# A change to a kernel

A Trainium2 kernel in raw Bass. Each change is traced through the code before it is run; then its result is given, and at the end why.

## The inputs

From the reference program:

~~~python
D_MODEL = 1024
BATCH = 1
SEQ = 256
DEPTH = 2
GRID_W = 64
CTX_LEN = 256
BRANCH_WIDTH = D_MODEL // 2
N_BRANCH = 3
HEAD_DIM = 64
NA_HEADS = BRANCH_WIDTH // HEAD_DIM
NA_KH_MAX = 8
NA_KW = 16
ROPE_THETA = 10000.0
NEG_INF = -1e30
POOL_WINDOWS = (2, 4, 8, 16)
POOL_GROUPS = len(POOL_WINDOWS)
POOL_GROUP_DIM = BRANCH_WIDTH // POOL_GROUPS
HY_ORDER = 2
HY_SHORT = 3
HY_EMB_DIM = 33
HY_FILTER_HIDDEN = 64
HY_MIN_DECAY = math.log(1e-2) / 0.3
HY_MAX_DECAY = math.log(1e-2) / 1.5
N_EXPERTS = 16
N_GROUPS = 4
EXPERTS_PER_GROUP = N_EXPERTS // N_GROUPS
TOP_K = 2
EXPERT_FF = D_MODEL // 2
N_MOD = 6
RMS_EPS = 1e-6
POOL_OFF = 3 * BRANCH_WIDTH
HY_OFF = POOL_OFF + BRANCH_WIDTH
GATE_OFF = HY_OFF + (HY_ORDER + 1) * BRANCH_WIDTH
IN_WIDTH = GATE_OFF + N_BRANCH * D_MODEL
kernel_name = 'hybrid_natten_pool_hyena_moe_dit'
~~~

The reference program's inputs, by name, type and shape:

~~~text
x: float32 [1, 256, 1024]
c: float32 [1, 1024]
ctx: float32 [1, 256, 1024]
c_ctx: float32 [1024]
norm1_g: float32 [2, 1024]
norm2_g: float32 [2, 1024]
w_mod: float32 [2, 1024, 6144]
b_mod: float32 [2, 6144]
w_in: float32 [2, 1024, 6656]
rpb: float32 [2, 8, 15, 31]
pool_w: float32 [2, 4, 128, 128]
pool_scale: float32 [2, 512]
hy_short_w: float32 [2, 3, 1536]
hy_short_b: float32 [2, 1536]
hy_w1: float32 [2, 33, 64]
hy_b1: float32 [2, 64]
hy_freq: float32 [2, 64]
hy_w2: float32 [2, 64, 64]
hy_b2: float32 [2, 64]
hy_w3: float32 [2, 64, 2048]
hy_skip: float32 [2, 2, 512]
w_branch: float32 [2, 3, 512, 1024]
w_out: float32 [2, 1024, 1024]
w_router: float32 [1024, 16]
router_bias: float32 [16]
w_gate_e: float32 [2, 16, 1024, 512]
w_up_e: float32 [2, 16, 1024, 512]
w_down_e: float32 [2, 16, 512, 1024]
final_g: float32 [1024]
~~~

## The kernel

This version passes the check below. Parts that the changes do not touch are left out, as marked.

~~~python
from contextlib import ExitStack
import concourse.bass as bass
from concourse import mybir
P = 128
D = 1024
DK = D // P
SEQ = 256
CTX = 256
NT = SEQ + CTX
DEPTH = 2
BW = D // 2
BK = BW // P
# ... lines 13 to 16 left out
E_N = 16
# ... lines 18 to 32 left out
AX = mybir.AxisListType
RS = 3
# ... lines 35 to 42 left out
MERGE_C = 18
OUT_C = 4
EXP_C = 6 * E_N
# ... lines 46 to 52 stand in the diff
C_TAP = C_PS + BK
C_SB = C_TAP + NTAP * 12
C_SKIP = C_SB + 12
# ... lines 56 to 64 left out
def build(nc, a, out):
    ctx = ExitStack()
    with ctx:
        def sb(name, shape, dt=F32):
            return ctx.enter_context(nc.sbuf_tensor(name, shape, dt))
        def sem(name):
            return ctx.enter_context(nc.semaphore(name))
        def sems(name, n=DEPTH):
            return [sem(f"{name}{i}") for i in range(n)]
        def both(name):
            return [sem(name)] * DEPTH
# ... lines 76 to 81 left out
        slot_tok = [nc.dram_tensor(f"slot_tok{l}", [E_N * NT, 1], F32).ap() for l in range(DEPTH)]
# ... lines 83 to 88 left out
        dft_f = sb("dft_f", [P, 2, 512])
        dft_i = sb("dft_i", [P, 4, SEQ])
        square = sb("square", [P, 4, P])
        ident, perm, tri, ones = (square[:, i, :] for i in range(4))
        earlier = sb("earlier", [P, 16])
        edge = sb("edge", [P, BK, 16])
        nyq = sb("nyq", [P, 2])
        sel2 = sb("sel2", [P, 2])
# ... lines 97 to 102 stand in the diff
        poolw = sb("poolw", [P, BK, P])
        rbias = sb("rbias", [P, E_N])
        mods = sb("mods", [P, MOD_T, 2])
        gs = sb("gs", [P, 2, DK, 2])
        half_gate = sb("half_gate", [P, DK, 2])
        small = sb("small", [P, 16])
        MIX = 22528
        mix = sb("mix", [P, MIX])
        def area(o, n):
            assert o + n <= MIX
            return mix[:, o:o + n]
# ... lines 114 to 151 left out
        wrt = area(17472, DK * E_N).rearrange("p (k e) -> p k e", k=DK)
# ... lines 153 to 155 left out
        pT_s = area(10240, 3072).rearrange("p (i k t) -> p i k t", i=2, k=6)
        gate_t = work[:, 0:1024].rearrange("p (i t) -> p i t", i=2)
        mtmp = work[:, 1024:1536]
# ... lines 159 to 164 stand in the diff
        didx = sb("didx", [P, 2, 4], U32)
        cnt_u = sb("cnt_u", [P, 1], U32)
        wsel = sb("wsel", [P, 2, 4])
        zero_ids = area(6272, 64)
        hg = area(8192, 2048).rearrange("p (i d) -> p i d", i=2)
# ... lines 170 to 173 left out
        yb = area(15360, 2048).rearrange("p (i d) -> p i d", i=2)
        over_w = [area(0, 4096), area(17408, 4096)]
        over_idx = sb("over_idx", [P, 1], U32)
        xraw = [[area(17408, 2048), area(19456, 2048), area((0, 2048)[l], 2048)] + [ring[:, i] for i in range(RS)]
                for l in range(DEPTH)]
        w_flat = [t[:].rearrange("p a k n -> p (a k n)") for t in (w_hi, w_lo)]
        h_flat = [t[:].rearrange("p k t -> p (k t)") for t in (h_hi, h_lo)]
# ... lines 181 to 186 stand in the diff
        s_ld = sem("constants_loaded")
        s_ldl = sems("layer_params_loaded")
        ring_full = [sem(f"ring_full{i}") for i in range(RS)]
        ring_used = sem("ring_used")
        w_h = sem("weight_half_leading")
        w_l = sem("weight_half_split")
        w_u = sem("weight_half_used")
        h_h = sem("operand_leading")
        h_l = sem("operand_split")
        dve_c = sem("dve_chain")
        act_c = sem("act_chain")
        s_ce = sem("c_exp")
        s_cs = sem("c_silu")
# ... lines 200 to 206 left out
        n_sq = sem("norm_squares")
        n_mm = sem("norm_sums")
        n_a = sem("norm_mean")
        n_s = sem("norm_root")
        n_x = sem("norm_scaled")
        n_h = sem("norm_modulated")
        j_pe = sems("proj_products")
        j_c = sems("conv_centre")
        j_d = sems("proj_taken_dve")
        j_a = sems("proj_taken_act")
        pw_pe = both("pool_products")
        pw_a = both("pool_scaled")
        y_tp = sems("z_transposed")
        y_zt = sems("z_rows_ready")
        y_f = sems("spectrum_ready")
        y_m = sems("spectra_multiplied")
        y_i = sems("inverse_ready")
        y_z = sems("z_updated")
# ... lines 225 to 227 left out
        b_ld = [sems("bias_loaded", 2)] * DEPTH
        b_fix = sems("bias_masked")
        a_sc = sems("scores_ready")
        a_mx = sems("score_max_ready")
        a_ex = sems("exp_ready")
        a_nm = sems("probs_ready")
        a_tr = sems("probs_transposed")
        a_ev = sems("probsT_ready")
        a_pv = sems("attention_out")
        a_o = sems("attention_taken")
        g_pe = sems("merge_products")
        g_t = sems("gate_tanh")
        g_d = sems("merge_taken")
        o_pe = both("out_products")
        o_d = sems("residual_added")
# ... lines 243 to 259 stand in the diff
        x_hd = both("expert_in_dve")
# ... lines 261 to 268 stand in the diff
        x_hid = both("hidden_ready")
# ... lines 270 to 277 stand in the diff
        v_g = sems("over_gathered")
        v_pe = sems("over_products")
        v_mm = sems("over_weights_done")
        v_a = sems("over_tanh")
        v_d = sems("over_vector")
        v_s = sems("over_stored")
        v_done = sems("over_areas_free")
        v_t = sems("over_wait_taken")
        z_g = [sem(f"combine_gathered_tile{j}") for j in range(NT // P)]
# ... lines 287 to 290 left out
        e_t = sem("final_transposed")
        e_c = sem("final_copied")
        e_s = sem("output_stored")
# ... lines 294 to 347 left out
        def gate_up_chunk(l, s, i):
            n = (4, 8)[l]
            return i if s == 0 else n + (s - 1) * (n + n // 2) + i
        def down_chunk(l, s, i):
            n = (4, 8)[l]
            return gate_up_chunk(l, min(s + 1, EXP_C // (n + n // 2) - 1), n) + i if s + 1 < EXP_C // (n + n // 2) \
                else EXP_C - n // 2 + i
# ... lines 355 to 368 left out
        def _(sp):
            for dst, name in ((cc[:, 0, :], "c_cols"), (square[:], "square"), (sel2[:], "sel2"), (par[0][:], "par0"),
                              (xT[:], "x_cols")):
                sp.dma_start(dst, a[name]).then_inc(s_ld, 16)
            def slot_free(at):
                at -= RS
                if at < 0:
                    return
                for l in range(DEPTH):
# ... lines 378 to 384 stand in the diff
                if split_c[at]:
                    sp.wait_ge(w_l, halves_to[at])
                else:
                    sp.wait_ge(ring_used, direct_to[at])
            def expert_load(l, c):
# ... lines 390 to 396 stand in the diff
                    slot = c - (XS - RS)
                    ring_free(max(p for p in range(before_experts[l]) if p % RS == slot))
                elif c < 2 or l:
                    sp.wait_ge(q_lg[l], 2 * l + 1)
                else:
                    sp.wait_ge(t_st[l], 64 * l + 16 * (tcols(l) // P))
                name, e, h = expert_chunks[l][c]
                src = a[name][l, e].rearrange("(p k) n -> p (k n)", p=P)[:, h * 2048:(h + 1) * 2048]
                sp.dma_start(xraw[l][c % XS], src).then_inc(x_full[c % XS], 16)
            def tables(l):
                if l == 0:
                    for dst, name in ((dft_f[:], "dft_f"), (dft_i[:], "dft_i"), (edge[:], "edge"), (earlier[:], "earlier"),
                                      (nyq[:], "nyq"), (slot0[:], "slot0"), (tok_id[:], "tok_id"),
                                      (par[1][:], "par1"), (fin_g[:], "fin_g"), (rbias[:], "router_bias")):
                        sp.dma_start(dst, a[name]).then_inc(s_ldl[l], 16)
                else:
                    sp.wait_ge(z_x[l - 1], 16 * l)
                for dst, src in ((w3s, a["hy_w3"][l]), (decay, a["decay"]), (fz, a["filter_in"]),
                                 (fw1, a["hy_w1"][l]), (fw2, a["hy_w2"][l]),
                                 (poolw[:], a["pool_w"][l].rearrange("g c d -> c g d"))):
                    sp.dma_start(dst, src).then_inc(s_ldl[l], 16)
            for l in range(DEPTH):
                lo = before_experts[l - 1] if l else 0
                for at in range(lo, before_experts[l]):
# ... lines 421 to 433 left out
                    sp.dma_start(rview(at % RS, k), src).then_inc(ring_full[at % RS], 16)
# ... lines 435 to 438 left out
                sp.wait_ge(q_ix[l], l + 1)
                most = sp.value_load(cnt_u[0:1, 0:1], min_val=0, max_val=NT)
                sp.wait_ge(x_hd[l], 16 * l + 1)
                with sp.If(most > CAP[l]):
                    X = CAP[0] // CAP[l]
                    with sp.Fori(0, tcols(l) // CAP[l] - 1) as r:
                        with sp.Fori(0, E_N // X) as q:
# ... lines 446 to 448 left out
                            sp.wait_ge(x_y[l], 16 * l + E_N // X)
                            for x in range(X):
                                sp.wait_ge(v_done[l], b * (2 * X) + (x + 1))
                                for i in range(2):
                                    sp.dma_start(over_w[i].rearrange("p (e n) -> p e n", e=1),
                                                 gu[i][:, bass.ds(q * X + x, 1)]).then_inc(v_w[l], 16)
                            for x in range(X):
                                sp.wait_ge(v_done[l], b * (2 * X) + (X + x + 1))
                                sp.dma_start(over_w[0].rearrange("p (e n) -> p e n", e=1),
                                             dn[:, bass.ds(q * X + x, 1)]).then_inc(v_wd[l], 16)
            sp.wait_ge(e_c, 2)
            sp.dma_start(out[0, 0:P, :], htok[:, 0, :]).then_inc(e_s, 16)
            sp.wait_ge(e_c, 4)
            sp.dma_start(out[0, P:2 * P, :], htok[:, 1, :]).then_inc(e_s, 16)
            sp.wait_ge(e_s, 32)
        @block.gpsimd
        def _(pool):
            for l in range(DEPTH):
                T = tcols(l)
                nt = T // P
                def trail(q, slot, x, raw):
                    pool.wait_ge(w_h, q + 1)
                    pool.tensor_tensor(w_lo[:, slot], rview(raw, 8)[:, :, x * P:(x + 1) * P],
                                       w_hi[:, slot].bitcast(F32), ALU.subtract).then_inc(w_l, 1)
# ... lines 473 to 487 left out
                    for m in range(AHEAD, DK + AHEAD):
                        trail(n * DK + (q0 + m0 + m), m % WS, m % 2, (at_of[("merge", l, 0)] + merge_chunk(m)) % RS)
# ... lines 490 to 523 stand in the diff
                        in_offset=bass.IndirectOffsetOnAxis(ap=e, axis=0)).then_inc(done, 16)
                def store(s):
                    pool.wait_ge(x_ya[l], 16 * l + s + 1)
                    pool.wait_ge(x_yd[l], 16 * l + s + 1)
# ... lines 528 to 548 stand in the diff
                    pool.wait_ge(x_st[l][i], 128 * l + 16 * NS // 2)
                def combine(rows):
                    for j in range(nt):
                        for i in range(2):
                            pool.indirect_dma_start(
# ... lines 554 to 561 stand in the diff
                                           ).then_inc(v_t[l], 1)
                        gather(over_idx[:], hg[:, 0, :], v_g[l])
                        pool.wait_ge(v_d[l], b * 6 + 6)
                        pool.dma_start(y_rows[l][bass.ds(b * P + NS * P, P), :], yb[:, 0, :]).then_inc(v_s[l], 16)
                        pool.wait_ge(v_t[l], b + 1)
                        pool.wait_ge(v_s[l], b * 16 + 16)
                    combine(E_N * T)
# ... lines 569 to 571 left out
        def _(pe):
            mm = nc.tensor.matmul
            tp = nc.tensor.transpose
# ... lines 575 to 609 left out
            for l in range(DEPTH):
                T = tcols(l)
# ... lines 612 to 643 left out
                def filter_part(g):
                    if g == 0:
                        pe.wait_ge(s_ldl[l], 16 * (16 if l == 0 else 6))
                        mm(bank[2][0:HY_H, 0:SEQ], fw1, fz, start=True, stop=True).then_inc(f_p[l], 1)
# ... lines 648 to 844 left out
                def next_mod(g0, g1):
                    if l + 1 < DEPTH:
                        for g in range(g0, g1):
                            mod(l + 1, g)
                next_mod(0, 1)
                nt = T // P
# ... lines 851 to 855 left out
                for j in range(nt):
                    last = tp(bank[6][:, j * E_N:(j + 1) * E_N], logit[:, j * P:(j + 1) * P], ident[0:E_N, 0:E_N])
                last.then_inc(q_lg[l], 1)
                for j in range(nt):
                    if j >= 2:
                        pe.wait_ge(t_ev[l], 8 * l + 2 * (j - 1))
                    for i in range(2):
                        for k in range(4):
# ... lines 864 to 887 stand in the diff
                        pe.wait_ge(x_ha[l], 16 * l + e)
                        pe.wait_ge(x_hd[l], 16 * l + e)
                    for i in range(2):
                        for k in range(4):
                            last = tp(bank[i][:, k * P:(k + 1) * P], hg[:, e % 2, (4 * i + k) * P:(4 * i + k + 1) * P],
                                      ident)
                    last.then_inc(x_tr[l], 1)
# ... lines 895 to 901 stand in the diff
                    pe.wait_ge(x_ha[l], 16 * l + s + 1)
                    pe.wait_ge(x_hd[l], 16 * l + s + 1)
                    for w in range(2):
                        dst = bank[2 + w]
                        for h in range(2):
                            if l == 0:
                                c = gate_up_chunk(l, s, 2 * w + h)
# ... lines 909 to 914 left out
                                last.then_inc(x_u, 1)
                                continue
                            cs = [gate_up_chunk(l, s, 4 * w + 2 * h + x) for x in range(2)]
                            for c in cs:
                                landed(c)
                            for k in range(4):
                                for x, c in enumerate(cs):
# ... lines 922 to 924 left out
                                    if k == 3:
                                        last.then_inc(x_u, 1)
# ... lines 927 to 931 left out
                def down(s):
                    pe.wait_ge(x_hte[l], 32 * l + (2 - l) * (s + 1))
                    if s:
                        pe.wait_ge(x_ya[l], 16 * l + s)
                        pe.wait_ge(x_yd[l], 16 * l + s)
                    for h in range(2):
                        if l == 0:
# ... lines 939 to 946 left out
                            last.then_inc(x_u, 1)
                            continue
                        cs = [down_chunk(l, s, 2 * h + x) for x in range(2)]
                        for c in cs:
                            landed(c)
                        for k in range(2):
                            for o in range(2):
                                for x, c in enumerate(cs):
# ... lines 955 to 957 left out
                                    if k + o == 2:
                                        last.then_inc(x_u, 1)
                    pe.wait_ge(x_u, EXP_C * l + down_chunk(l, s, 2 + 2 * l - 1) + 1)
                    pe.nop().then_inc(x_y[l], 1)
                rows_t(0)
                for s in range(NS + 1):
# ... lines 964 to 969 left out
                    if s < NS:
                        hidden_t(s)
                pe.wait_ge(q_ix[l], l + 1)
                most = pe.value_load(cnt_u[0:1, 0:1], min_val=0, max_val=NT)
# ... lines 974 to 979 stand in the diff
                            for k in range(4):
                                last = tp(bank[i][:, k * P:(k + 1) * P], hg[:, 0, (4 * i + k) * P:(4 * i + k + 1) * P],
                                          ident)
                        last.then_inc(v_pe[l], 1)
                        pe.wait_ge(v_d[l], b * 6 + 2)
                        for x in range(X):
                            cols = slice(x * M, (x + 1) * M)
                            pe.nop().then_inc(v_done[l], 1)
                            pe.wait_ge(v_w[l], b * (32 * X) + (32 * x + 32))
# ... lines 989 to 993 left out
                            pe.wait_ge(v_mm[l], b * (2 * X) + (x + 1))
# ... lines 995 to 1000 left out
                        for x in range(X):
                            cols = slice(x * M, (x + 1) * M)
                            pe.nop().then_inc(v_done[l], 1)
                            pe.wait_ge(v_wd[l], b * (16 * X) + (16 * x + 16))
# ... lines 1005 to 1010 left out
                            pe.wait_ge(v_mm[l], b * (2 * X) + (X + x + 1))
                        pe.nop().then_inc(v_pe[l], 1)
                    pe.wait_ge(v_d[l], (T // CAP[l] - 1) * NS * 6)
                with pe.Else():
                    pe.nop()
                if l + 1 < DEPTH:
                    pe.wait_ge(x_ya[l], 16 * l + NS)
                    pe.wait_ge(x_yd[l], 16 * l + NS)
# ... lines 1019 to 1021 left out
                pe.wait_ge(z_f[l], 4 * l + nt)
                pe.wait_ge(x_ya[l], 16 * l + NS)
                pe.wait_ge(x_yd[l], 16 * l + NS)
# ... lines 1025 to 1037 left out
        def _(act):
            A = nc.scalar.activation
            def norm_act_root(inst, cols, nstream):
# ... lines 1041 to 1043 left out
                for k in range(DK):
                    if k >= 2:
                        act.wait_ge(n_mm, inst * DK + k - 1)
                    A(sqb[:, k % 2, 0:cols], xT[:, k, 0:cols], ACT.Square).then_inc(n_sq, 1)
                act.wait_ge(n_a, inst + 1)
                A(nrm[:, 1, 0:cols], nrm[:, 0, 0:cols], ACT.Sqrt).then_inc(n_s, 1)
            def norm_act_scale(inst, cols, nstream):
                for k in range(DK):
                    act.wait_ge(n_x, inst * DK + k + 1)
                    if inst == 4:
                        A(hT[:, k, 0:cols], hT[:, k, 0:cols], ACT.Identity, scale=fin_g[:, k:k + 1]).then_inc(n_h, 1)
# ... lines 1055 to 1061 left out
                    if w == 0:
                        act.wait_ge(n_h, inst * DK + k + 1)
                        A(h_hi[:, k, :], hT[:, k, :], ACT.Copy).then_inc(h_h, 1)
# ... lines 1065 to 1067 left out
            def mod_rows(l, g):
# ... lines 1069 to 1071 left out
                A(mrow[:, g % 2, :], mbank(l, g)[:, :], ACT.Copy).then_inc(m_ev[l], 1)
# ... lines 1073 to 1089 left out
            A(cc[:, 1, :], cc[:, 0, :], ACT.Exp, scale=-1.0).then_inc(s_ce, 1)
# ... lines 1091 to 1093 left out
            for l in range(DEPTH):
                T = tcols(l)
# ... lines 1096 to 1098 left out
                def lead(q, slot, x, raw, full):
# ... lines 1100 to 1102 left out
                    A(w_hi[:, slot], rview(raw, 8)[:, :, x * P:(x + 1) * P], ACT.Copy).then_inc(w_h, 1)
# ... lines 1104 to 1113 left out
                for g in range(12):
# ... lines 1115 to 1119 left out
                    if g in (0, 2):
                        act.wait_ge(f_d[l], 8 * l + 1 + g // 2)
                        A(fhid[0:HY_H, 1 + g // 2, :], fhid[0:HY_H, 0, :], ACT.Sin).then_inc(f_a[l], 1)
# ... lines 1123 to 1134 left out
                def take_tiles(n):
                    for g in range(done[0], done[0] + n):
# ... lines 1137 to 1143 left out
                        if g < 20:
                            A(qT[:, g - 16, 0:T], b[:, 0:T], ACT.Copy, scale=DH ** -0.5).then_inc(j_a[l], 1)
                        elif g < 24:
                            A(kT[:, g - 20, :], b[:, :], ACT.Copy).then_inc(j_a[l], 1)
                        else:
                            h, j = divmod(g - 24, 4)
                            A(vtok[:, j, h * 256:(h + 1) * 256], b[:, 0:256], ACT.Copy).then_inc(j_a[l], 1)
                    done[0] += n
                for n in range(2 * S):
                    if n:
                        act.wait_ge(y_f[l], 4 * n)
                    for j in range(2):
                        act.wait_ge(y_tp[l], 2 * n + j + 1)
                        A(zt[:, j, :], bank[4 + j][:, :], ACT.Copy).then_inc(y_zt[l], 1)
# ... lines 1158 to 1181 left out
                def attended(h):
                    act.wait_ge(a_pv[l], h + 1)
                    c, p0 = h // 2, (h % 2) * DH
                    A(qT[p0:p0 + DH, c, 0:T], bank[7][p0:p0 + DH, 0:T], ACT.Copy).then_inc(a_o[l], 1)
# ... lines 1186 to 1197 left out
                with act.Fori(0, 3) as n:
                    for m in range(DK):
# ... lines 1200 to 1204 left out
                        A(gate_t[:, m % 2, 0:T], bank[m % 2][:, 0:T], ACT.Tanh, scale=0.5).then_inc(g_t[l], 1)
                act.wait_ge(g_pe[l], 3 * 2 * DK)
                for k in range(DK):
                    act.wait_ge(g_d[l], 2 + 2 * DK + k + 1)
                    A(h_hi[:, k, 0:T], merged[:, k, 0:T], ACT.Copy).then_inc(h_h, 1)
# ... lines 1210 to 1216 left out
                nt = T // P
                act.wait_ge(q_lg[l], 2 * l + 1)
                A(logit[:, 0:T], bank[7][0:E_N, 0:T], ACT.Copy).then_inc(q_ex[l], 1)
                act.wait_ge(q_lg[l], 2 * l + 2)
                A(rt[:, 1, 0:nt * E_N], bank[6][:, 0:nt * E_N], ACT.Exp, scale=-1.0).then_inc(q_ex[l], 1)
# ... lines 1222 to 1228 left out
                def split(c):
                    act.wait_ge(x_full[c % XS], 16 * (c // XS + 1))
                    if c >= XH:
                        act.wait_ge(x_u, c - XH + 1)
                    A(xhi[c % XH], xraw[0][c % XS], ACT.Copy).then_inc(x_wh, 1)
                def splits(cs):
                    if l == 0:
                        for c in cs:
                            split(c)
                def rows_in(e):
# ... lines 1239 to 1243 left out
                    A(heT_hi[:, 0:4, :], bank[0][:, :].rearrange("p (k t) -> p k t", k=4), ACT.Copy).then_inc(x_hh, 1)
                    A(heT_hi[:, 4:8, :], bank[1][:, :].rearrange("p (k t) -> p k t", k=4), ACT.Copy).then_inc(x_ha[l], 1)
                def tanh(s):
                    act.wait_ge(x_u, EXP_C * l + gate_up_chunk(l, s, 2 * l + 1) + 1)
                    A(thb[:, s % 2, :], bank[2][:, :], ACT.Tanh, scale=0.5).then_inc(x_th[l], 1)
                def hid_in(s):
                    act.wait_ge(x_ht[l], 16 * l + s + 1)
                    A(hidT[:, 0, :, :] if l else hidT_hi, bank[4][:, :].rearrange("p (k t) -> p k t", k=4), ACT.Copy
                      ).then_inc(x_hte[l], 1)
                def y_out(s):
                    act.wait_ge(x_y[l], 16 * l + s + 1)
# ... lines 1255 to 1260 stand in the diff
                for s in range(NS + 1):
                    if s < NS:
                        splits([gate_up_chunk(0, s, 3)] + ([down_chunk(0, s - 1, 0)] if s else []))
                        tanh(s)
                        splits([down_chunk(0, s - 1, 1)] if s else [])
                    else:
                        splits([down_chunk(0, s - 1, i) for i in range(2)])
# ... lines 1268 to 1275 left out
                act.wait_ge(q_ix[l], l + 1)
                most = act.value_load(cnt_u[0:1, 0:1], min_val=0, max_val=NT)
                with act.If(most > CAP[l]):
                    with act.Fori(0, (T // CAP[l] - 1) * NS) as b:
                        act.wait_ge(v_pe[l], b * 4 + 2)
                        A(thb[:, 0, :], bank[2][:, :], ACT.Tanh, scale=0.5).then_inc(v_a[l], 1)
# ... lines 1282 to 1284 left out
                for j in range(nt):
                    act.wait_ge(z_g[j], 32 * (l + 1))
                    A(fa[:, j, :], fa[:, j, :], ACT.Copy, scale=wsel[:, 0, j:j + 1]).then_inc(z_s[l], 1)
            norm_act(4, SEQ, 1)
            for j in range(2):
                for i in range(2):
                    act.wait_ge(e_t, 2 * j + i + 1)
                    A(htok[:, j, i * 512:(i + 1) * 512], bank[2 * j + i][:, :], ACT.Copy).then_inc(e_c, 1)
        @block.vector
        def _(dve):
            V = nc.vector
            chain = [0]
            def link(ins, n=1):
                chain[0] += n
                ins.then_inc(dve_c, 1)
                dve.wait_ge(dve_c, chain[0])
# ... lines 1301 to 1349 left out
            for l in range(DEPTH):
                T = tcols(l)
# ... lines 1352 to 1489 left out
                def maxes(h):
# ... lines 1491 to 1495 left out
                    for i, (x, s) in enumerate(units):
# ... lines 1497 to 1507 left out
                        V.tensor_reduce(pstat[:, k, 0:1], b[:, 0:w], AX.X, ALU.max, negate=True).then_inc(a_mx[l], 1)
# ... lines 1509 to 1548 left out
                nt = T // P
                NE = nt * E_N
                G4 = nt * 4
                def r16(i):
                    return rt[:, i, 0:NE]
                def r4(i):
                    return rt[:, i, 0:NE].rearrange("p (g k) -> p g k", k=4)
                def r1(i):
                    return rt[:, i, 0:G4]
                def rje(i):
                    return rt[:, i, 0:NE].rearrange("p (j e) -> p j e", e=E_N)
# ... lines 1560 to 1563 left out
                def place(src, dst, view):
# ... lines 1565 to 1571 left out
                    link(V.tensor_tensor(pairs[1], pairs[1],
                                         earlier[:].rearrange("p (i j) -> p i j", i=4).unsqueeze(1)
                                         .to_broadcast([P, g, 4, 4]), ALU.mult))
                    link(V.tensor_tensor(pairs[0], pairs[0], pairs[1], ALU.add))
                    link(V.tensor_reduce(d, pairs[0], AX.X, ALU.add))
                place(r16(2), r16(3), lambda v: v.rearrange("p (g k) -> p g k", k=4))
                link(V.tensor_scalar(r16(4), r16(3), 1.5, None, ALU.is_lt))
                link(V.tensor_tensor(r16(5), r16(4), r16(2), ALU.mult))
# ... lines 1580 to 1598 stand in the diff
                link(V.tensor_reduce(rt[:, 13, 0:nt], rje(12), AX.X, ALU.max))
                link(V.tensor_reduce(rt[:, 14, 0:nt], rje(12), AX.X, ALU.add))
# ... lines 1601 to 1607 stand in the diff
                link(V.tensor_tensor(r16(16), r16(16), r16(9), ALU.mult))
                link(V.tensor_reduce(wsel[:, 1, 0:nt], rje(16), AX.X, ALU.add))
                link(V.tensor_reduce(rt[:, 17, 0:nt], rje(9), AX.X, ALU.add))
                link(V.tensor_tensor(wsel[:, 0, 0:nt], rt[:, 17, 0:nt], wsel[:, 1, 0:nt], ALU.subtract))
                def split(c):
# ... lines 1613 to 1626 stand in the diff
                        V.tensor_copy(heT[:, 0, 4:8, :], bank[1][:, :].rearrange("p (k t) -> p k t", k=4)
                                      ).then_inc(x_hd[l], 1)
                        return
                    dve.wait_ge(x_hh, e + 1)
                    V.tensor_tensor(heT_lo[:, 0:4, :], bank[0][:, :].rearrange("p (k t) -> p k t", k=4),
                                    heT_hi[:, 0:4, :].bitcast(F32), ALU.subtract)
                    dve.wait_ge(x_ha[l], e + 1)
                    V.tensor_tensor(heT_lo[:, 4:8, :], bank[1][:, :].rearrange("p (k t) -> p k t", k=4),
                                    heT_hi[:, 4:8, :].bitcast(F32), ALU.subtract).then_inc(x_hd[l], 1)
# ... lines 1636 to 1639 left out
                def hidden(s):
                    dve.wait_ge(x_th2[l], 16 * l + s + 1)
                    dve.wait_ge(x_u, EXP_C * l + gate_up_chunk(l, s, 4 * l + 3) + 1)
# ... lines 1643 to 1645 left out
                def hid_in(s):
                    if l == 0:
                        dve.wait_ge(x_hte[l], 2 * s + 1)
# ... lines 1649 to 1654 stand in the diff
                    V.tensor_copy(yb[:, s % 2, 512:1024], bank[6][:, :]).then_inc(x_yd[l], 1)
                NS = E_N * CAP[l] // P
                splits(range(XH))
                rows_in(0)
                for s in range(NS + 1):
                    if s < NS:
                        splits([gate_up_chunk(0, s, 3)] + ([down_chunk(0, s - 1, 0)] if s else []))
# ... lines 1662 to 1666 left out
                    if s + 1 < NS:
                        splits([gate_up_chunk(0, s + 1, 0)])
                        rows_in(s + 1)
                        splits([gate_up_chunk(0, s + 1, i) for i in (1, 2)])
                    if s:
                        y_out(s - 1)
                    if s < NS:
                        hid_in(s)
                most = dve.value_load(cnt_u[0:1, 0:1], min_val=0, max_val=NT)
# ... lines 1676 to 1681 stand in the diff
                        V.tensor_copy(heT[:, 0, 0:4, :], bank[0][:, :].rearrange("p (k t) -> p k t", k=4))
                        V.tensor_copy(heT[:, 0, 4:8, :], bank[1][:, :].rearrange("p (k t) -> p k t", k=4)
                                      ).then_inc(v_d[l], 1)
# ... lines 1685 to 1696 left out
                        V.tensor_copy(yb[:, 0, 512:1024], bank[6][:, :]).then_inc(v_d[l], 1)
# ... lines 1698 to 1715 left out
def shape_constants():
# ... lines 1717 to 1733 left out
    ident = np.eye(P)
# ... lines 1735 to 1740 left out
    tri = np.triu(np.ones((P, P)), 1)
# ... lines 1742 to 1753 left out
    edge = np.ones((BK, 16))
    for g in range(BK):
        w = 2 << g
        for x in range(16):
            tt = x if x < 8 else n - 16 + x
            edge[g, x] = w / (min(tt + w - w // 2, n) - max(tt - w // 2, 0))
# ... lines 1760 to 1765 stand in the diff
    fr = np.linspace(1e-4, bands - 1, bands, dtype=np.float32)
    an = np.float32(2.0 * np.pi / n) * np.arange(n, dtype=np.float32)
    z = np.concatenate([tl[:, None], np.cos(fr[None, :] * an[:, None]), -np.sin(fr[None, :] * an[:, None])], axis=-1)
# ... lines 1769 to 1815 left out
~~~

## The check

Each version is built for the chip and then run in the instruction-level simulator with its race detector on. The run must end, and the outputs must be finite and agree with the reference within bounds. A version can fail by a data race, a semaphore race, a deadlock, NaN or inf, wrong values, a read of memory that it has not written, or a refusal by the build. The simulator fills memory that was never written with NaN and refuses most reads of bytes that still belong to an earlier tile.

## Change 1, to the kernel above

~~~diff
--- before.py
+++ after.py
@@ -46,7 +46,6 @@
 CAP = [128, 64]
 XS = 6
 XH = 3
-X_DVE = 1536
 HALVES = 2 * (IN_C + 2 * MERGE_C // 3 + OUT_C)
 C_G1, C_G2, C_BMOD = 0, 8, 16
 C_PS = C_BMOD + MOD_T
@@ -97,6 +96,7 @@
         csil = sb("csil", [P, DK, 32])
         slot0 = sb("slot0", [P, DEPTH, E_N])
         tok_id = sb("tok_id", [P, 4])
+        tok_r = sb("tok_r", [P, 4, 2], F32R)
         par = [sb(f"par{l}", [P, C_N]) for l in range(DEPTH)]
         fin_g = sb("fin_g", [P, DK])
         cc = sb("cc", [P, 3, DK * 2])
@@ -159,6 +159,7 @@
         htok = area(0, 4096).rearrange("p (j d) -> p j d", j=4)
         rt = area(4096, 2048).rearrange("p (i x) -> p i x", i=32)
         logit = area(6528, 512)[0:E_N, :]
+        iota = area(5504, 128)
         wide = area(6528, 512).rearrange("p (i x) -> p i x", i=2)
         ids_f = area(6144, 128)[0:64, :]
         tidx = sb("tidx", [P, 64], U32)
@@ -181,6 +182,7 @@
         xhi, xlo = ([w_flat[i][:, 0:2048], w_flat[i][:, 2048:4096], h_flat[i][:, 0:2048]] for i in range(2))
         heT_hi, heT_lo = (h_flat[i][:, 2048:3072].rearrange("p (k t) -> p k t", k=DK) for i in range(2))
         hidT_hi, hidT_lo = (h_flat[i][:, 3072:3584].rearrange("p (k t) -> p k t", k=FK) for i in range(2))
+        one_hot = [h_flat[i][:, 3584:4096].rearrange("p (j r) -> p j r", j=4) for i in range(2)]
         fa = area(0, 4096).rearrange("p (j d) -> p j d", j=4)
         fb = area(8192, 4096).rearrange("p (j d) -> p j d", j=4)
         bank = [ctx.enter_context(nc.psum_tensor(f"bank{i}", [P, 512], F32)) for i in range(8)]
@@ -243,17 +245,16 @@
         t_pe = both("rows_transposed")
         t_ev = both("rows_copied")
         t_st = both("rows_stored")
-        q_z = both("zeros_ready")
-        q_zd = both("slot_table_cleared")
+        q_io = both("iota_loaded")
         q_lg = both("logits_ready")
         q_ex = both("logits_exp")
         q_m = both("experts_chosen")
         q_rk = both("ranks_ready")
         q_ix = both("slots_ready")
-        q_sc = both("slots_scattered")
-        q_tb = both("slot_table_loaded")
-        q_tt = both("slot_table_transposed")
+        q_oh = both("slot_one_hot_ready")
+        q_ot = both("slot_token_ready")
         q_ti = both("token_index_ready")
+        v_tab = sems("over_slot_table")
         x_g = [sems("rows_gathered", 2)] * DEPTH
         x_tr = both("expert_rows_transposed")
         x_ha = both("expert_in_act")
@@ -261,8 +262,7 @@
         x_hh = sem("expert_in_leading")
         x_full = [sem(f"expert_weights_loaded{i}") for i in range(XS)]
         x_wh = sem("expert_weights_leading")
-        x_wd = sem("expert_weights_split_dve")
-        x_wp = sem("expert_weights_split_pool")
+        x_wd = sem("expert_weights_split")
         x_u = sem("expert_weights_used")
         x_th = both("expert_tanh")
         x_th2 = both("gate_silu_ready")
@@ -270,8 +270,8 @@
         x_ht = both("hidden_transposed")
         x_hte = both("hiddenT_ready")
         x_y = both("expert_out_ready")
-        x_ya = both("expert_out_act")
-        x_yd = both("expert_out_dve")
+        x_ya = both("expert_out_first")
+        x_yd = both("expert_out_second")
         x_st = [sems("expert_out_stored", 2)] * DEPTH
         v_w = sems("over_gate_up_loaded")
         v_wd = sems("over_down_loaded")
@@ -378,7 +378,6 @@
                     if at < before_experts[l] <= at + RS:
                         c = EXP_C - RS + (at + RS) % RS
                         sp.wait_ge(x_wd, EXP_C * l + c + 1)
-                        sp.wait_ge(x_wp, EXP_C * l + c + 1)
                         return
                 ring_free(at)
             def ring_free(at):
@@ -390,7 +389,6 @@
                 if c >= XS:
                     if l == 0:
                         sp.wait_ge(x_wd, EXP_C * l + c - XS + 1)
-                        sp.wait_ge(x_wp, EXP_C * l + c - XS + 1)
                     else:
                         sp.wait_ge(x_u, EXP_C * l + c - XS + 1)
                 elif c >= XS - RS:
@@ -490,34 +488,14 @@
                 for m in range(AHEAD, DK):
                     trail(q0 + m0 + 3 * DK + m, m % WS, m % 2, at_of[("out", l, m // 2)] % RS)
                 pool.wait_ge(o_d[l], 8 * streams(l))
-                pool.memset(zero_ids, 0.0).then_inc(q_z[l], 1)
-                pool.wait_ge(q_z[l], l + 1)
-                pool.dma_start(slot_tok[l].rearrange("(p x) o -> p (x o)", p=P), zero_ids).then_inc(q_zd[l], 16)
-                pool.wait_ge(q_zd[l], 16 * (l + 1))
+                pool.dma_start(iota, a["iota"]).then_inc(q_io[l], 16)
                 for j in range(nt):
                     pool.wait_ge(t_ev[l], 8 * l + 2 * (j + 1))
                     pool.dma_start(h_rows[l][j * P:(j + 1) * P, :], htok[:, j, :]).then_inc(t_st[l], 16)
-                pool.wait_ge(q_ix[l], l + 1)
-                for j in range(nt):
-                    for i in range(2):
-                        pool.indirect_dma_start(
-                            out=slot_tok[l], out_offset=bass.IndirectOffsetOnAxis(ap=didx[:, i, j:j + 1], axis=0),
-                            in_=tok_id[:, j:j + 1], in_offset=None).then_inc(q_sc[l], 16)
-                pool.wait_ge(q_sc[l], 16 * 2 * (nt if l == 0 else nt + NT // P))
-                pool.dma_start(ids_f, slot_tok[l].rearrange("(r s) o -> r (s o)", s=P)).then_inc(q_tb[l], 16)
-                def split(c):
-                    pool.wait_ge(x_wh, c + 1)
-                    if c >= XH:
-                        pool.wait_ge(x_u, c - XH + 1)
-                    pool.tensor_tensor(xlo[c % XH][:, X_DVE:2048], xraw[0][c % XS][:, X_DVE:2048],
-                                       xhi[c % XH][:, X_DVE:2048].bitcast(F32), ALU.subtract).then_inc(x_wp, 1)
-                def splits(cs):
-                    if l == 0:
-                        for c in cs:
-                            split(c)
-                splits((0, 1))
-                pool.wait_ge(q_ti[l], l + 1)
                 pool.wait_ge(t_st[l], 64 * l + 16 * nt)
+                def gather_rows(b):
+                    pool.wait_ge(q_ti[l], 16 * l + b + 1)
+                    gather(tidx[:, b:b + 1], hg[:, b % 2, :], x_g[l][b % 2])
                 def gather(e, dst, done):
                     pool.indirect_dma_start(
                         out=dst, out_offset=None, in_=h_rows[l][0:tcols(l), :],
@@ -528,21 +506,15 @@
                     pool.dma_start(y_rows[l][s * P:(s + 1) * P, :], yb[:, s % 2, :]).then_inc(x_st[l][s % 2], 16)
                 NS = E_N * CAP[l] // P
                 for e in range(2):
-                    gather(tidx[:, e:e + 1], hg[:, e, :], x_g[l][e])
-                splits((2,))
+                    gather_rows(e)
                 for s in range(NS + 1):
                     if s < NS:
                         if s == 0:
                             pool.wait_ge(x_tr[l], 16 * l + 1)
-                            gather(tidx[:, 2:3], hg[:, 0, :], x_g[l][0])
-                        splits([gate_up_chunk(0, s, 3)] + ([down_chunk(0, s - 1, 0), down_chunk(0, s - 1, 1)] if s else []))
+                            gather_rows(2)
                         if s + 3 < NS:
                             pool.wait_ge(x_tr[l], 16 * l + s + 2)
-                            gather(tidx[:, s + 3:s + 4], hg[:, (s + 1) % 2, :], x_g[l][(s + 1) % 2])
-                        if s + 1 < NS:
-                            splits([gate_up_chunk(0, s + 1, i) for i in range(3)])
-                    elif l == 0:
-                        splits((down_chunk(0, s - 1, 0), down_chunk(0, s - 1, 1)))
+                            gather_rows(s + 3)
                     if s:
                         store(s - 1)
                 for i in range(2):
@@ -554,8 +526,20 @@
                                 out=(fa if i == 0 else fb)[:, j, :], out_offset=None, in_=y_rows[l][0:rows, :],
                                 in_offset=bass.IndirectOffsetOnAxis(ap=didx[:, i, j:j + 1], axis=0)
                             ).then_inc(z_g[j], 16)
+                pool.wait_ge(q_ix[l], l + 1)
                 most = pool.value_load(cnt_u[0:1, 0:1], min_val=0, max_val=NT)
                 with pool.If(most > CAP[l]):
+                    pool.memset(zero_ids, 0.0).then_inc(v_tab[l], 1)
+                    pool.wait_ge(v_tab[l], 1)
+                    pool.dma_start(slot_tok[l].rearrange("(p x) o -> p (x o)", p=P), zero_ids).then_inc(v_tab[l], 16)
+                    pool.wait_ge(v_tab[l], 17)
+                    for j in range(nt):
+                        for i in range(2):
+                            pool.indirect_dma_start(
+                                out=slot_tok[l], out_offset=bass.IndirectOffsetOnAxis(ap=didx[:, i, j:j + 1], axis=0),
+                                in_=tok_id[:, j:j + 1], in_offset=None).then_inc(v_tab[l], 16)
+                    pool.wait_ge(v_tab[l], 17 + 32 * nt)
+                    pool.dma_start(ids_f, slot_tok[l].rearrange("(r s) o -> r (s o)", s=P)).then_inc(v_tab[l], 16)
                     with pool.Fori(0, (T // CAP[l] - 1) * NS) as b:
                         pool.wait_ge(v_d[l], b * 6 + 1)
                         pool.tensor_tensor(zero_ids[:, 1:2], zero_ids[:, 0:1], zero_ids[:, 0:1], ALU.add
@@ -864,24 +848,32 @@
                             last = tp(bank[2 * (j % 2) + i][:, k * P:(k + 1) * P],
                                       hT[:, 4 * i + k, j * P:(j + 1) * P], ident)
                         last.then_inc(t_pe[l], 1)
+                next_mod(1, 3)
                 pe.wait_ge(q_m[l], l + 1)
                 msk = rt[:, 0, :].rearrange("p (j e) -> p j e", e=E_N)
-                for j in range(nt):
-                    for i in range(j + 1):
-                        mm(bank[7][:, j * E_N:(j + 1) * E_N], tri if i == j else ones, msk[:, i, :],
-                           start=i == 0, stop=i == j)
-                for i in range(nt):
-                    last = mm(bank[7][:, 64:64 + E_N], ones, msk[:, i, :], start=i == 0, stop=i == nt - 1)
-                last.then_inc(q_rk[l], 1)
-                next_mod(1, 4)
-                pe.wait_ge(q_tb[l], 16 * (l + 1))
-                tp(bank[6][:, 64:128], ids_f, ident[0:64, 0:64]).then_inc(q_tt[l], 1)
-                next_mod(4, 5)
+                mm(bank[7][:, 0:nt * E_N], tri, rt[:, 0, 0:nt * E_N], start=True, stop=False)
+                mm(bank[7][:, E_N:2 * E_N], ones, msk[:, 0, :], start=False, stop=nt == 2)
+                if nt == 4:
+                    mm(bank[7][:, 2 * E_N:4 * E_N], ones, rt[:, 20, 0:2 * E_N], start=False, stop=True)
+                mm(bank[7][:, 64:64 + E_N], ones, rt[:, 20, 32:48], start=True, stop=True).then_inc(q_rk[l], 1)
+                NS = E_N * CAP[l] // P
+                M = CAP[l]
+                def slot_tokens(b):
+                    pe.wait_ge(q_oh[l], 16 * l + b + 1)
+                    if b >= 4:
+                        pe.wait_ge(q_ti[l], 16 * l + b // 2 * 2 - 2)
+                    for j in range(nt):
+                        last = mm(bank[6 + b // 2 % 2][:, 128 + 2 * b:130 + 2 * b], one_hot[b % 2][:, j, :], tok_r[:, j, :],
+                                  start=j == 0, stop=j == nt - 1)
+                    last.then_inc(q_ot[l], 1)
+                for b in range(4):
+                    slot_tokens(b)
+                next_mod(3, 5)
+                for b in range(4, NS):
+                    slot_tokens(b)
                 if l + 1 < DEPTH:
                     pe.wait_ge(m_tk[l + 1], MOD_G * (l + 1) + MOD_EARLY)
                 pe.wait_ge(t_ev[l], 8 * l + 2 * nt)
-                NS = E_N * CAP[l] // P
-                M = CAP[l]
                 def rows_t(e):
                     pe.wait_ge(x_g[l][e % 2], 128 * l + 16 * (e // 2 + 1))
                     if e:
@@ -895,7 +887,6 @@
                 def taken(c):
                     pe.wait_ge(x_wh, c + 1)
                     pe.wait_ge(x_wd, c + 1)
-                    pe.wait_ge(x_wp, c + 1)
                 def landed(c):
                     pe.wait_ge(x_full[c % XS], 16 * (EXP_C // XS * l + c // XS + 1))
                 def gate_up(s):
@@ -974,6 +965,8 @@
                 with pe.If(most > CAP[l]):
                     X = CAP[0] // CAP[l]
                     pe.wait_ge(x_y[l], 16 * l + NS)
+                    pe.wait_ge(v_tab[l], 33 + 32 * nt)
+                    tp(bank[6][:, 64:128], ids_f, ident[0:64, 0:64]).then_inc(v_tab[l], 1)
                     with pe.Fori(0, (T // CAP[l] - 1) * NS) as b:
                         pe.wait_ge(v_g[l], b * 16 + 16)
                         for i in range(2):
@@ -1255,6 +1248,8 @@
                     if s >= 2:
                         act.wait_ge(x_st[l][s % 2], 128 * l + 16 * (s // 2))
                     A(yb[:, s % 2, 0:512], bank[5][:, :], ACT.Copy).then_inc(x_ya[l], 1)
+                    if l == 0:
+                        A(yb[:, s % 2, 512:1024], bank[6][:, :], ACT.Copy).then_inc(x_yd[l], 1)
                 NS = E_N * CAP[l] // P
                 splits(range(XH))
                 rows_in(0)
@@ -1580,19 +1575,49 @@
                 link(V.tensor_reduce(r1(6), r4(5), AX.X, ALU.add))
                 place(r1(6), r1(7), lambda v: v.rearrange("p (j g) -> p j g", g=4))
                 link(V.tensor_scalar(r1(8), r1(7), 0.5, None, ALU.is_lt))
-                V.tensor_tensor(r4(0), r4(4), r1(8).unsqueeze(2).to_broadcast([P, G4, 4]), ALU.mult
-                                ).then_inc(q_m[l], 1)
+                link(V.tensor_tensor(r4(0), r4(4), r1(8).unsqueeze(2).to_broadcast([P, G4, 4]), ALU.mult))
+                if nt == 4:
+                    link(V.tensor_tensor(rt[:, 20, 0:16], rt[:, 0, 0:16], rt[:, 0, 16:32], ALU.add))
+                    link(V.tensor_tensor(rt[:, 20, 16:32], rt[:, 20, 0:16], rt[:, 0, 32:48], ALU.add))
+                    V.tensor_tensor(rt[:, 20, 32:48], rt[:, 20, 16:32], rt[:, 0, 48:64], ALU.add).then_inc(q_m[l], 1)
+                else:
+                    V.tensor_tensor(rt[:, 20, 32:48], rt[:, 0, 0:16], rt[:, 0, 16:32], ALU.add).then_inc(q_m[l], 1)
                 dve.wait_ge(q_m[l], l + 1)
+                if l == 0:
+                    link(V.tensor_copy(tok_r[:], tok_id[:].unsqueeze(2).to_broadcast([P, 4, 2])))
                 link(V.tensor_tensor(r16(9), r16(0), r16(1), ALU.mult))
                 link(V.tensor_reduce(rt[:, 10, 0:nt], rje(9), AX.X, ALU.add))
                 link(V.reciprocal(rt[:, 11, 0:nt], rt[:, 10, 0:nt]))
                 link(V.tensor_scalar(rt[:, 11, 0:nt], rt[:, 11, 0:nt], 0.5, None, ALU.mult))
                 link(V.tensor_tensor(rje(9), rje(9), rt[:, 11, 0:nt].unsqueeze(2).to_broadcast([P, nt, E_N]), ALU.mult))
                 dve.wait_ge(q_rk[l], l + 1)
-                link(V.tensor_tensor(rje(12), bank[7][:, 0:NE].rearrange("p (j e) -> p j e", e=E_N),
+                NS = E_N * CAP[l] // P
+                X = CAP[0] // CAP[l]
+                ranks = rt[:, 25, 0:NE].rearrange("p (j e) -> p j e", e=E_N)
+                link(V.tensor_copy(rt[:, 25:27, :].rearrange("p i x -> p (i x)")[:, 0:64 + E_N], bank[7][:, 0:64 + E_N]))
+                link(V.scalar_tensor_tensor(rje(19), ranks, 1.0, rje(0), ALU.add, ALU.mult))
+                dve.wait_ge(q_io[l], 16 * (l + 1))
+                def slot_one_hot(b):
+                    if b >= 2:
+                        dve.wait_ge(q_ot[l], 16 * l + b - 1)
+                    V.tensor_tensor(one_hot[b % 2][:, 0:nt, :].rearrange("p j (x r) -> p j x r", x=X),
+                                    iota[:, 0:CAP[l]].unsqueeze(1).unsqueeze(1).to_broadcast([P, nt, X, CAP[l]]),
+                                    rje(19)[:, :, b * X:(b + 1) * X].unsqueeze(3).to_broadcast([P, nt, X, CAP[l]]),
+                                    ALU.is_equal).then_inc(q_oh[l], 1)
+                def token_index(b, n):
+                    dve.wait_ge(q_ot[l], 16 * l + b + n)
+                    V.tensor_copy(tidx[:, b:b + n],
+                                  bank[6 + b // 2 % 2][:, 128 + 2 * b:128 + 2 * (b + n)].rearrange("p (b x) -> p b x", x=2)[:, :, 0]
+                                  ).then_inc(q_ti[l], n)
+                slot_one_hot(0)
+                slot_one_hot(1)
+                token_index(0, 2)
+                slot_one_hot(2)
+                slot_one_hot(3)
+                link(V.tensor_tensor(rje(12), ranks,
                                      slot0[:, l, :].unsqueeze(1).to_broadcast([P, nt, E_N]), ALU.add))
                 for i in range(1, T // CAP[l]):
-                    link(V.tensor_scalar(rje(18), bank[7][:, 0:NE].rearrange("p (j e) -> p j e", e=E_N),
+                    link(V.tensor_scalar(rje(18), ranks,
                                          float(i * CAP[l]), float((E_N - 1) * CAP[l]), ALU.is_ge, ALU.mult))
                     link(V.tensor_tensor(r16(12), r16(12), r16(18), ALU.add))
                 link(V.scalar_tensor_tensor(r16(12), r16(12), 1.0, r16(0), ALU.add, ALU.mult))
@@ -1601,7 +1626,7 @@
                 link(V.tensor_tensor(rt[:, 14, 0:nt], rt[:, 14, 0:nt], rt[:, 13, 0:nt], ALU.subtract))
                 link(V.tensor_scalar(didx[:, 0, 0:nt], rt[:, 14, 0:nt], -1.0, None, ALU.add))
                 link(V.tensor_scalar(didx[:, 1, 0:nt], rt[:, 13, 0:nt], -1.0, None, ALU.add))
-                link(V.tensor_reduce(rt[:, 15, 0:1], bank[7][:, 64:64 + E_N], AX.X, ALU.max))
+                link(V.tensor_reduce(rt[:, 15, 0:1], rt[:, 26, 0:E_N], AX.X, ALU.max))
                 V.tensor_copy(cnt_u[:], rt[:, 15, 0:1]).then_inc(q_ix[l], 1)
                 link(V.tensor_tensor(rje(16), rje(12), rt[:, 13, 0:nt].unsqueeze(2).to_broadcast([P, nt, E_N]),
                                      ALU.is_equal))
@@ -1613,14 +1638,17 @@
                     dve.wait_ge(x_wh, c + 1)
                     if c >= XH:
                         dve.wait_ge(x_u, c - XH + 1)
-                    V.tensor_tensor(xlo[c % XH][:, 0:X_DVE], xraw[0][c % XS][:, 0:X_DVE],
-                                    xhi[c % XH][:, 0:X_DVE].bitcast(F32), ALU.subtract).then_inc(x_wd, 1)
+                    V.tensor_tensor(xlo[c % XH], xraw[0][c % XS], xhi[c % XH].bitcast(F32), ALU.subtract
+                                    ).then_inc(x_wd, 1)
                 def splits(cs):
                     if l == 0:
                         for c in cs:
                             split(c)
-                dve.wait_ge(q_tt[l], l + 1)
-                V.tensor_copy(tidx[:], bank[6][:, 64:128]).then_inc(q_ti[l], 1)
+                token_index(2, 2)
+                for b in range(4, NS, 2):
+                    slot_one_hot(b)
+                    slot_one_hot(b + 1)
+                    token_index(b, 2)
                 def rows_in(e):
                     if l:
                         dve.wait_ge(x_tr[l], 16 * l + e + 1)
@@ -1649,6 +1677,8 @@
                         V.tensor_tensor(hidT_lo, bank[4][:, :].rearrange("p (k t) -> p k t", k=4),
                                         hidT_hi.bitcast(F32), ALU.subtract).then_inc(x_hte[l], 1)
                 def y_out(s):
+                    if l == 0:
+                        return
                     dve.wait_ge(x_y[l], 16 * l + s + 1)
                     if s >= 2:
                         dve.wait_ge(x_st[l][s % 2], 128 * l + 16 * (s // 2))
@@ -1676,6 +1706,9 @@
                 with dve.If(most > CAP[l]):
                     for i in range(2):
                         dve.wait_ge(x_st[l][i], 128 * l + 16 * NS // 2)
+                    dve.wait_ge(v_tab[l], 34 + 32 * nt)
+                    V.tensor_copy(tidx[:], bank[6][:, 64:128]).then_inc(v_tab[l], 1)
+                    dve.wait_ge(v_tab[l], 35 + 32 * nt)
                     with dve.Fori(0, (T // CAP[l] - 1) * NS) as b:
                         V.tensor_copy(over_idx[:], tidx[:, bass.ds(b + NS, 1)]).then_inc(v_d[l], 1)
                         dve.wait_ge(v_pe[l], b * 4 + 1)
@@ -1760,6 +1793,7 @@
     c["edge"] = np.broadcast_to(edge, (P, BK, 16))
     c["earlier"] = np.broadcast_to(np.tril(np.ones((4, 4)), -1).reshape(16), (P, 16))
     c["slot0"] = np.broadcast_to(np.arange(E_N) * np.array(CAP)[:, None], (P, DEPTH, E_N))
+    c["iota"] = np.broadcast_to(np.arange(1, P + 1), (P, P))
     c["tok_id"] = np.arange(4)[None, :] * P + np.arange(P)[:, None]
     tl = np.linspace(0.0, 1.0, n, dtype=np.float32)
     bands = (HY_E - 1) // 2
~~~

### Trace

1. Hunks in order.
 - `X_DVE` is deleted.
 - New SBUF `tok_r` [P,4,2] F32R (32 bytes per partition).
 - `iota = area(5504,128)`.
 - `one_hot` = columns 3584:4096 of `h_flat[0]` and `h_flat[1]`.
 - Semaphores: out go `q_z, q_zd, q_sc, q_tb, q_tt, x_wp`; in come `q_io, q_oh, q_ot`, and `v_tab` per layer.
 - SP drops its `x_wp` waits.
 - Pool: the table build moves into the overflow `If`, the splits go, and gathers wait on `q_ti` per block.
 - PE: rank sums are regrouped in bank 7; `slot_tokens` uses banks 6 and 7; `next_mod` is regrouped; an overflow transpose goes to bank 6.
 - ACT: `y_out` also copies bank 6 at l=0.
 - DVE: prefix sums in rt row 20, ranks in rows 25:27, one-hots, `token_index`, whole splits; `y_out` is empty at l=0.
 - Constant `iota` = 1..128.

2. Places. `rt` row i starts at 4096+64i, so `iota` 5504..5632 is rows 22 and 23. Printed rows reach 20, then 25 and 26 (5696..5824). `ids_f` starts at 6144 and `zero_ids` at 6272. Does anything visible write rows 22 or 23? No printed line does. The `pairs` definition is left out. The iota DMA follows `pool.wait_ge(o_d[l], 8 * streams(l))`, and DVE waits `q_io >= 16*(l+1)` before the first one-hot.
 In `h_flat`, `heT` ends at 3072 and `hidT` at 3584, and `xhi/xlo` take 0:2048; `one_hot` is disjoint from all three. Earlier PE reads of `h_hi/h_lo` belong to the out product, which precedes `q_rk` on PE. The Trainium skill says matmuls complete in program order, and DVE waits `q_rk`.

3. Rank sums, nt=4. The first matmul (start) clears bank 7's bits and writes columns 0:64 with tri products. Columns 16:32 then add ones×m0. Columns 32:64 add ones×`rt[:,20,0:32]`, which is m0+m1 and m0+m1+m2. Block j receives every earlier tile. Columns 64:80 start a fresh group with the total. Does that start damage 0:64? By the Trainium skill's PSUM page `first_mm` clears bits, not data, and nothing accumulates there later. On the chip the missing stop on columns 0:16 matters little, since `last_mm` behaves as plain. For nt=2, the total is m0+m1 and block 1 gets m0. Row 20 is built by linked adds, and the last one raises `q_m`, which PE awaits.

4. One-hot. `rje(19)` = (rank+1)·mask; iota starts at 1, so masked-out tokens (0) match nothing and ranks ≥ CAP match nothing. At l=0, X=1 gives [P,4,1,128]; at l=1, X=2 gives [P,2,2,64] and rows x·64+r, which agrees with slot e·64+rank. Three free dims per operand is the same width as the `earlier` broadcast and fits a three-pattern op. An unused slot sums to 0, a valid row, as the zeroed table gave.
 `tok_r` is written through `link` at l=0 before any `q_oh`; ids up to 511 need 9 bits, and the one-hot selects one term, so the reduced-precision matmul dtype should hold them. Both operands are F32R.

5. Handshake, l=0 (NS=16). b=0,1: no reuse wait. PE writes bank 6 columns 128:132; `token_index(0,2)` waits `q_ot >= 2` and sets `q_ti=2`. b=2: DVE waits `q_ot >= 1`; PE writes bank 7. b=4: DVE waits `q_ot >= 3`, so block 2 has finished with `one_hot[0]`; PE waits `q_ti >= 2`, so bank 6 has been read. b=6: PE waits `q_ti >= 4`. b=15: PE waits `q_ti >= 12`, blocks 10 and 11 of bank 7. DVE raises both one-hots of a pair before its `token_index`, so no cycle arises between the two. Totals are 16, matching base `16*l`; l=1 runs to 24.
 Does PE touch the bank DVE reads? DVE reads bank 7 for ranks before one-hot 0. During `token_index(0,2)` PE has at most been told of block 1. Later, PE in bank 6 and DVE in bank 7 alternate under the two waits.

6. `then_inc(q_ti[l], n)` with n=2: the Trainium skill's summary says compute semaphores increment by 1, while DMA uses 16. Is 2 refused? No printed compute increment exceeds 1, so some build risk remains. The wait arithmetic tolerates it: `gather_rows(1)` needs 2.

7. `next_mod`. Groups 1-2 move ahead of the ranks and 3-4 before `slot_tokens(4)`. Old group 4 came after the `q_tt` transpose, while DVE went on from `q_tt`. Could group 4 now need a DVE take that sits after every `token_index`? That would deadlock. The bodies of `mod`, `mbank` and the takes are left out, so this stays an open risk. The old code ran groups 1-3 while DVE read ranks from bank 7, and group 4 while it read bank 6, so at least those groups do not share the respective banks.

8. Lost orderings. Pool used to wait `q_ix` before scattering; now it waits `q_ix` before `value_load`, so `cnt_u` and the linked `didx` are complete. DVE used to be ordered after its own `cnt_u` write through `q_tt`. Now a later `link` on the same strict-FIFO engine stands between, and its completion wait covers the earlier write. `wsel` is linked before `token_index(2,2)`, so the gather chain leading to ACT's `z_g` covers it.

9. Splits. DVE subtracts all 2048 columns after `x_wh` and, for c≥3, after `x_u`. PE waits `x_wh` and `x_wd`. SP's reuse wait on `x_wd` covers ACT's read too, since DVE waited `x_wh`. Pool's share has no remaining printed waiter.

10. `y_out` at l=0. ACT waits `x_y` and `x_st`, then copies banks 5 and 6 and raises `x_ya` and `x_yd`; PE `down(s)` waits on both. DVE lost its `x_y` wait: can `hid_in(s)` overwrite `hidT_lo` while down(s-1) reads it? DVE waits `x_hte >= 2s+1`, raised by ACT after `x_ht` of `hidden_t(s)`. The place of down(s-1) lies in the left-out lines ahead of `hidden_t(s)` in the loop, and PE is in order; that closes it. At l=1 DVE raises `x_yd` from 16 upward, after layer 0's stores and combine.

11. Overflow branch. v_tab: memset 1, clear 17, 2·nt scatters to 17+32nt, load 33+32nt, PE 34+32nt, DVE 35+32nt; each wait is a full total of all prior increments. The Trainium skill says to dedicate a semaphore to DMA, which must be 0 at first DMA use, and here it is already 1. Does the PE transpose into bank 6 hit the last `y_out` read? Pool waited every `x_st`, hence `x_yd`, before starting the table. DVE's `tidx` overwrite also follows all stores, hence all gathers.

12. `hg` gathers start sooner, but `t_st` for all tiles is awaited first. `down(0)` writing bank 6 needs DVE's hidden rows, issued after every `token_index`. Semaphore count drops by one.

13. Weighing. No printed line yields a certain fault. The riskiest new access is PE rewriting bank 6 or 7 for block b≥4, closed by `pe.wait_ge(q_ti[l], 16 * l + b // 2 * 2 - 2)`. What remains is the hidden `mod` dependency, the increment of 2, and unseen users of rt rows 22 and 23. The forecast is that it passes.

Verdict before the run: it passes the check (chance of passing: 79 in 100).

### Result

The version passed the check.

## Why change 1 passed

A near version failed with a data race:

~~~text
PsumBankConflict: PSUM bank conflict (core 0): PE WRITE(bank7) and the earlier DVE READ(bank7) both use PSUM bank 7, partitions 0-31, and nothing orders them: the earlier instruction is DVE instruction #500 and engine PE is only synchronized with DVE instructions through #498.
Prior Instruction I-11341 : DVE TensorTensor out=[dt.float32@mix_set+4864:[[22528, 128], [1, 64]]] in=[dt.float32@bank7_set:[[512, 128], [1, 64]], dt.float32@slot0_set:[[32, 128], [0, 4], [1, 16]]] op=AluOpType.add  update:S[dve_chain]++1
[cut]
~~~

From that version to this one (the hunks that bear on the fault; one other is left out):

~~~diff
--- before.py
+++ after.py
@@ -861,6 +861,8 @@
                 def slot_tokens(b):
                     pe.wait_ge(q_oh[l], 16 * l + b + 1)
+                    if b >= 4:
+                        pe.wait_ge(q_ti[l], 16 * l + b // 2 * 2 - 2)
                     for j in range(nt):
-                        last = mm(bank[7][:, 128 + 2 * b:130 + 2 * b], one_hot[b % 2][:, j, :], tok_r[:, j, :],
+                        last = mm(bank[6 + b // 2 % 2][:, 128 + 2 * b:130 + 2 * b], one_hot[b % 2][:, j, :], tok_r[:, j, :],
                                   start=j == 0, stop=j == nt - 1)
                     last.then_inc(q_ot[l], 1)
@@ -1592,6 +1594,7 @@
                 NS = E_N * CAP[l] // P
                 X = CAP[0] // CAP[l]
-                link(V.scalar_tensor_tensor(rje(19), bank[7][:, 0:NE].rearrange("p (j e) -> p j e", e=E_N), 1.0, rje(0),
-                                            ALU.add, ALU.mult))
+                ranks = rt[:, 25, 0:NE].rearrange("p (j e) -> p j e", e=E_N)
+                link(V.tensor_copy(rt[:, 25:27, :].rearrange("p i x -> p (i x)")[:, 0:64 + E_N], bank[7][:, 0:64 + E_N]))
+                link(V.scalar_tensor_tensor(rje(19), ranks, 1.0, rje(0), ALU.add, ALU.mult))
                 dve.wait_ge(q_io[l], 16 * (l + 1))
                 def slot_one_hot(b):
@@ -1605,5 +1608,5 @@
                     dve.wait_ge(q_ot[l], 16 * l + b + n)
                     V.tensor_copy(tidx[:, b:b + n],
-                                  bank[7][:, 128 + 2 * b:128 + 2 * (b + n)].rearrange("p (b x) -> p b x", x=2)[:, :, 0]
+                                  bank[6 + b // 2 % 2][:, 128 + 2 * b:128 + 2 * (b + n)].rearrange("p (b x) -> p b x", x=2)[:, :, 0]
                                   ).then_inc(q_ti[l], n)
                 slot_one_hot(0)
@@ -1612,8 +1615,8 @@
                 slot_one_hot(2)
                 slot_one_hot(3)
-                link(V.tensor_tensor(rje(12), bank[7][:, 0:NE].rearrange("p (j e) -> p j e", e=E_N),
+                link(V.tensor_tensor(rje(12), ranks,
                                      slot0[:, l, :].unsqueeze(1).to_broadcast([P, nt, E_N]), ALU.add))
                 for i in range(1, T // CAP[l]):
-                    link(V.tensor_scalar(rje(18), bank[7][:, 0:NE].rearrange("p (j e) -> p j e", e=E_N),
+                    link(V.tensor_scalar(rje(18), ranks,
                                          float(i * CAP[l]), float((E_N - 1) * CAP[l]), ALU.is_ge, ALU.mult))
                     link(V.tensor_tensor(r16(12), r16(12), r16(18), ALU.add))
@@ -1624,5 +1627,5 @@
                 link(V.tensor_scalar(didx[:, 0, 0:nt], rt[:, 14, 0:nt], -1.0, None, ALU.add))
                 link(V.tensor_scalar(didx[:, 1, 0:nt], rt[:, 13, 0:nt], -1.0, None, ALU.add))
-                link(V.tensor_reduce(rt[:, 15, 0:1], bank[7][:, 64:64 + E_N], AX.X, ALU.max))
+                link(V.tensor_reduce(rt[:, 15, 0:1], rt[:, 26, 0:E_N], AX.X, ALU.max))
                 V.tensor_copy(cnt_u[:], rt[:, 15, 0:1]).then_inc(q_ix[l], 1)
                 link(V.tensor_tensor(rje(16), rje(12), rt[:, 13, 0:nt].unsqueeze(2).to_broadcast([P, nt, E_N]),
~~~

The fragile place is bank 7 after the ranks arrive. `slot_one_hot(2)` and `slot_one_hot(3)` release PE to write blocks 2 and 3, and `bank[6 + b // 2 % 2]` puts both in bank 7. DVE's next instruction there is the `rje(12)` add.

What keeps it right is the linked copy `link(V.tensor_copy(rt[:, 25:27, :]...[:, 0:64 + E_N], bank[7][:, 0:64 + E_N]))`. It completes before the first `q_oh` increment, and PE waits on `q_oh` before any block. The later rank and count reads take `ranks` and `rt[:, 26, 0:E_N]`, which are SBUF.

In the near version that add read bank 7. The message shows it: output at 4864 = 4096 + 12·64, so row 12; 64 columns, so layer 0; with `slot0` as second input. PE was synchronized only through DVE #498, and the read is #500. The PE write is likely block 2 or 3; the message does not name it.

The deciding rule comes from the message and from the Trainium skill's PSUM page: two engines in one bank and quadrant at once collide even at disjoint columns. Alternating banks alone would leave blocks 2 and 3 beside that read (not run). The remaining bank 7 reads, in `token_index`, are ordered by `q_ot` before and, for every pair with a later block in the bank, by the later `q_oh` increments after; what next writes bank 7 after a layer's last pair is not printed.

On a chip. No chip run of this version is shown, and a pass in the simulator leaves that open.

The trace in hindsight. The forecast was right. Step 5 decided it with "DVE reads bank 7 for ranks before one-hot 0", but it did not quote the linked copy that makes this true. The rest recounts: rows 22 and 23, `q_ti` >= 12 at block 15, 24 at the end of layer 1, 35 + 32·nt.

Step 13 picked the `q_ti` wait as the closing line. Each even block's `q_oh` already follows the preceding `token_index` on DVE, so the run shows more about the copy.

Step 4's dtype of `one_hot`, step 7's `mod` groups and step 10's place of `down` rested on left-out lines. Step 7's inference also did not cover group 4 beside a bank 7 read. The pass settles the increment of 2 for the build and the simulator, and the `mod` doubt and rows 22 and 23 for the simulator only.

To carry over. When a change adds matmul outputs to a PSUM bank that another engine still reads, list every later read of that bank, disjoint columns included. Check that each is either complete before the semaphore increment that releases the new write, or ordered after that write by a wait, as `token_index` is by `q_ot`.
